# A change to a kernel

A Trainium2 kernel in Tile. Each change is traced through the code before it is run; then its result is given, and at the end why.

## The inputs

From the reference program:

~~~python
D_MODEL = 1024
BATCH = 1
SEQ = 256
DEPTH = 2
DEC_BATCH = 8
DEC_SEQ = 16
PAST_LEN = 512
CHUNK = 64
N_HEADS = 8
N_KV_HEADS = 2
HEAD_DIM = 64
GQA_GROUP = N_HEADS // N_KV_HEADS
ROT_DIM = HEAD_DIM // 4
ROPE_THETA = 500000.0
WINDOW = 128
WIN_CHUNKS = WINDOW // CHUNK
SSM_HEADS = 16
SSM_HEAD_DIM = 64
SSM_INNER = SSM_HEADS * SSM_HEAD_DIM
SSM_GROUPS = 2
SSM_STATE = 128
SSM_CHUNK = 64
CONV_WIDTH = 4
CONV_DIM = SSM_INNER + 2 * SSM_GROUPS * SSM_STATE
GM_WIDTH = 512
GM_GROUPS = 4
GM_GROUP_DIM = GM_WIDTH // GM_GROUPS
GM_CHUNK = 128
D_FF = 4 * D_MODEL
N_BRANCH = 3
Q_W = N_HEADS * HEAD_DIM
KV_W = N_KV_HEADS * HEAD_DIM
N_IN = Q_W + 2 * KV_W + SSM_INNER + CONV_DIM + SSM_HEADS + 2 * GM_WIDTH + N_BRANCH * D_MODEL
EPS = 1e-6
kernel_name = 'hybrid_streaming_encoder_step'
~~~

The reference program's inputs, by name, type and shape:

~~~text
x_prompt: float32 [1, 256, 1024]
x_sample: float32 [8, 16, 1024]
c_prompt: float32 [1, 1024]
c_sample: float32 [8, 1024]
cache_attn_k: float32 [2, 8, 128, 2, 64]
cache_attn_v: float32 [2, 8, 128, 2, 64]
state_ssm: float32 [2, 8, 16, 64, 128]
state_conv: float32 [2, 8, 3, 1536]
w_ada: float32 [2, 1024, 6144]
b_ada: float32 [2, 6144]
g_mix: float32 [2, 1024]
w_in: float32 [2, 1024, 7440]
sinks: float32 [2, 8]
conv_w: float32 [2, 4, 1536]
conv_b: float32 [2, 1536]
dt_bias: float32 [2, 16]
a_log: float32 [2, 16]
d_skip: float32 [2, 16]
ssm_norm_w: float32 [2, 1024]
gm_ln_g: float32 [2, 512]
gm_ln_b: float32 [2, 512]
gm_w_s: float32 [2, 4, 128, 128]
gm_b_s: float32 [2, 4, 128]
w_attn_o: float32 [2, 512, 1024]
w_ssm_o: float32 [2, 1024, 1024]
w_gm_o: float32 [2, 512, 1024]
w_out: float32 [2, 1024, 1024]
g_ff: float32 [2, 1024]
w_ff1: float32 [2, 1024, 4096]
w_ff2: float32 [2, 4096, 1024]
g_final: float32 [1024]
~~~

## The kernel

This version passes the check below.

~~~python
import math
from contextlib import ExitStack
import numpy as np
import concourse.bass as bass
import concourse.tile as tile
from concourse import mybir
from concourse._compat import with_exitstack
F32 = mybir.dt.float32
F32R = mybir.dt.float32r
AF = mybir.ActivationFunctionType
ALU = mybir.AluOpType
AX = mybir.AxisListType
L = 2
D = 1024
T = 384
NC = 10
TM = T + NC
NP = 256
KD = 8
U = 1024
UKV = 544
EPS = 1e-6
GC = math.sqrt(2.0 / math.pi)
NEG = -1e30
AHEAD = 1000
SPARE = [[12 + 6 * n for n in range(12)] + [83 + a * n for n in range(b)] for a, b in ((5, 12), (7, 4))]
def _layout(*fields):
    at, out = 0, {}
    for name, width in fields:
        out[name] = (at, width)
        at += width
    return out, at
SM, SMW = _layout(
    ("b_ada", 48), ("g_mix", 8), ("g_ff", 8), ("ssm_w", 8), ("conv_w", 48), ("conv_b", 12),
    ("dskip", 8), ("sink_s", 2), ("dt_bias", 16), ("a_log", 16), ("sinks", 8),
)
CN, CNW = _layout(
    ("ident", 128), ("t1", 128), ("t1s", 128), ("s1", 128), ("s1s", 128),
    ("sel", 8), ("cos", 24), ("sin", 24),
)
GM, GMW = _layout(("ln_g", 512), ("ln_b", 512), ("bs", 512), ("wp", 512), ("ws", 512))
GROUPS, NU = _layout(
    ("gu", 4), ("gv", 4), ("q", 4), ("xbc", 12), ("gm", 12), ("attn", 12), ("z", 8), ("ssm", 16), ("out", 8), ("ff1", 32), ("ff2", 32),
)
XBC = [0, 1, 2, 3, 8, 10, 4, 5, 6, 7, 9, 11]
ADA = [(k, 8 + k) for k in range(8)] + [(k, k + 1) for k in range(16, 24, 2)] + [(24 + k, 32 + k) for k in range(8)] + [(k, k + 1) for k in range(40, 48, 2)]
@with_exitstack
def trunk_kernel(ctx, tc, x_in, c_in, w_ada, sm_in, gf_in, cn_in, wst, wkv, gmc, kc_in, vc_in, hs_in, cs_in,
                 y_out, kp_out, vp_out, sp_out, ks_out, vs_out, ss_out, co_out, gv_out):
    nc = tc.nc
    pe, act, dve, pool, sp = nc.tensor, nc.scalar, nc.vector, nc.gpsimd, nc.sync
    cpool = ctx.enter_context(tc.tile_pool(name="cpool", bufs=1))
    wpool = ctx.enter_context(tc.tile_pool(name="wpool", bufs=1))
    pspool = ctx.enter_context(tc.tile_pool(name="pspool", bufs=1, space=bass.MemoryType.PSUM))
    ids = [0]
    def nm(s):
        ids[0] += 1
        return f"{s}{ids[0]}"
    def psum(tag, bufs):
        return pspool.tile([128, 512], F32, tag=tag, name=nm(tag), bufs=bufs)
    def acc():
        return psum("acc", 3)
    def mx():
        return psum("mx", 3)
    def yi():
        return psum("yi", 1)
    def yy():
        return psum("yy", 1)
    def mm(out, lhsT, rhs, start, stop):
        pe.matmul(out, lhsT, rhs, start=start, stop=stop, skip_group_check=True)
    def one(shape, name):
        return cpool.tile(list(shape), F32, name=name)
    sc = one([128, KD, 32], "sc")
    cn = one([128, CNW], "cn")
    sm = one([128, L, SMW], "sm")
    gfin = one([128, KD], "gfin")
    x = one([128, KD, T], "x")
    ones = one([128, 128], "ones")
    s1r = cpool.tile([128, 128], F32R, name="s1r")
    eps1 = one([128, 1], "eps1")
    eps4 = one([128, 1], "eps4")
    cpad = one([128, 2, 128], "cpad")
    sp.dma_start(out=sc, in_=c_in)
    for k in range(0, KD, 2):
        sp.dma_start(out=x[:, k:k + 2, :], in_=x_in[:, k:k + 2, :])
    sp.dma_start(out=cn, in_=cn_in)
    sp.dma_start(out=sm, in_=sm_in)
    pool.memset(ones, 1.0)
    pool.memset(eps1, EPS)
    pool.memset(eps4, 4.0 * EPS)
    pool.memset(cpad, 0.0)
    def const(name):
        o, w = CN[name]
        return cn[:, o:o + w]
    ident, t1, t1s, s1, s1s, sel = (const(n) for n in ("ident", "t1", "t1s", "s1", "s1s", "sel"))
    cos, sin = (const(n).rearrange("p (i d) -> p i d", i=3) for n in ("cos", "sin"))
    def small(l, name):
        o, w = SM[name]
        return sm[:, l, o:o + w]
    def transpose(out, in_):
        pe.transpose(out, in_, ident)
    def raw_tile():
        return wpool.tile([128, U], F32, tag="raw", name=nm("raw"), bufs=4)
    def hot():
        return tc.high_priority(offset=AHEAD)
    def split(raw, n, place=None, bufs=4):
        hi = (place or wpool).tile([128, U], F32R, tag="whi", name=nm("whi"), bufs=bufs)
        lo = (place or wpool).tile([128, U], F32R, tag="wlo", name=nm("wlo"), bufs=bufs)
        with hot():
            act.copy(hi[:, :n], raw[:, :n])
            dve.tensor_tensor(lo[:, :n], raw[:, :n], hi[:, :n].bitcast(F32), ALU.subtract)
        return hi[:, :n], lo[:, :n]
    class Stream:
        def __init__(self, l):
            self.l, self.at, self.n, self.ready, self.part = l, {}, 0, [], iter(())
        def unit(self, group, *place):
            if self.ready:
                return self.ready.pop(0)
            n = self.at.get(group, 0)
            self.at[group] = n + 1
            self.n += 1
            if self.n in SPARE[self.l]:
                self.part = ada(*flow[self.l].pop(0))
            next(self.part, None)
            r = raw_tile()
            sp.dma_start(out=r[:, :U], in_=wst[self.l, GROUPS[group][0] + n])
            return split(r, U, *place)
        def fetch(self, group):
            self.ready.append(self.unit(group))
    def f_block(out, w, acts, k0, nk, nk_all):
        whi, wlo = w
        for k in range(nk):
            a, b = whi[:, k * 128:(k + 1) * 128], wlo[:, k * 128:(k + 1) * 128]
            hi, lo = acts[k0 + k]
            mm(out, a, hi, k0 + k == 0, False)
            mm(out, a, lo, False, False)
            mm(out, b, hi, False, k0 + k == nk_all - 1)
    def f_blocks(outs, ws, acts):
        for k in range(KD):
            f_chunk(outs, ws, acts, k)
    def f_chunk(outs, ws, acts, k):
        c = slice(k * 128, (k + 1) * 128)
        hi, lo = acts[k]
        for out, (whi, wlo) in zip(outs, ws):
            mm(out, whi[:, c], hi, k == 0, False)
            mm(out, wlo[:, c], hi, False, False)
        for out, (whi, wlo) in zip(outs, ws):
            mm(out, whi[:, c], lo, False, k == KD - 1)
    def t_group(outs, units, n, kper, acts):
        k = 0
        for whi, wlo in units:
            for kk in range(kper):
                a, b = whi[:, kk * n:(kk + 1) * n], wlo[:, kk * n:(kk + 1) * n]
                hi, lo = acts[k]
                for i in range(3):
                    c = slice(i * 128, (i + 1) * 128)
                    mm(outs[i][:, :n], hi[:, c], a, k == 0, False)
                    mm(outs[i][:, :n], lo[:, c], a, False, False)
                    mm(outs[i][:, :n], hi[:, c], b, False, k == KD - 1)
                k += 1
    def bc(ap, shape, axis):
        return ap.unsqueeze(axis).to_broadcast(list(shape))
    def bt(ap):
        return bc(ap, (128, 8, 16), 2)
    def smp(ap):
        return ap.rearrange("p (b t) -> p b t", b=8)
    def to_hl(hi, lo, t):
        act.copy(hi, t)
        dve.tensor_tensor(lo, t, hi.bitcast(F32), ALU.subtract)
    mod = {}
    def ada(l, a, b, raws=raw_tile, bank=acc):
        if l not in mod:
            mod[l] = cpool.tile([128, 48, NC], F32, tag="mod", name=nm("mod"), bufs=2)
        w = [raws() for _ in range(2)]
        for u in range(2):
            sp.dma_start(out=w[u][:, :U], in_=w_ada[l, ADA.index((a, b)), u])
        yield
        p = bank()
        for u in range(2):
            for k in range(4):
                mm(p[32 * k:32 * k + 32, 0:256], sc[:, 4 * u + k, :], w[u][:, k * 256:(k + 1) * 256], u == 0, u == 1)
        s = ck()[:, 0:256]
        dve.tensor_copy(s, p[:, 0:256])
        yield
        for j in range(2):
            transpose(p[:, 256 + j * 128:384 + j * 128], s[:, j * 128:(j + 1) * 128])
        t = wpool.tile([128, 2, NC], F32, tag="adar", name=nm("adar"), bufs=2)
        dve.tensor_reduce(t, p[:, 256:512].rearrange("p (c k n) -> p c n k", c=2, k=4)[:, :, 0:NC], AX.X, ALU.add)
        two = slice(a, b + 1, b - a)
        dve.tensor_tensor(mod[l][:, two, :], t, bc(small(l, "b_ada")[:, two], (128, 2, NC), 2), ALU.add)
    def finish(step):
        for _ in step:
            pass
    flow = [[(0, *p) for p in ADA[8:]] + [(1, *p) for p in ADA[:8]], [(1, *p) for p in ADA[8:]]]
    def ck():
        return wpool.tile([128, T], F32, tag="ck", name=nm("ck"), bufs=4)
    class Norm:
        def __init__(self):
            self.n, self.parts = 0, []
        def add(self, ap, last_tanh=True):
            t = wpool.tile([128, T], F32, tag="sqa", name=nm("sqa"), bufs=1) if self.n == 0 else ck()
            if self.n < KD - 1:
                act.activation(t, ap, AF.Square)
            else:
                act.activation(t[:, :NP], ap[:, :NP], AF.Square)
                pool.tensor_tensor(t[:, NP:], ap[:, NP:], ap[:, NP:], ALU.mult)
            self.n += 1
            if self.n == 6 and last_tanh:
                act.activation(wpool.tile([128, 1], F32, tag="root", name=nm("root"), bufs=1), t[:, 0:1], AF.Sqrt)
            if 1 < self.n < KD:
                dve.tensor_tensor(self.parts[0], self.parts[0], t, ALU.add)
            else:
                self.parts.append(t)
        def rstd(self, eps):
            p = mx()
            v, r = p[:, 400:403], p[:, :T]
            for j, a in enumerate(self.parts):
                for i in range(3):
                    mm(v[:, i:i + 1], a[:, i * 128:(i + 1) * 128], ones[:, 0:1], j + i == 0, j + i == 3)
            d = wpool.tile([128, 3], F32, tag="sd", name=nm("sd"), bufs=2)
            act.activation(d, v, AF.Sqrt, bias=eps, scale=1.0 / D)
            dve.reciprocal(d, d)
            g = ck()
            for i in range(3):
                c = slice(i * 128, (i + 1) * 128)
                if i == 1:
                    act.mul(g[:, c], ident, d[:, i:i + 1])
                else:
                    dve.tensor_scalar(g[:, c], ident, d[:, i:i + 1], None, ALU.mult)
                mm(r[:, c], ones, g[:, c], True, True)
            return r
    def hchunks(width=T):
        return [
            (wpool.tile([128, TM], F32R, tag="hhi", name=nm("hhi"), bufs=KD)[:, :width],
             wpool.tile([128, TM], F32R, tag="hlo", name=nm("hlo"), bufs=KD)[:, :width])
            for _ in range(KD)
        ]
    def modulated(l, k, rstd, which, gname, out, place):
        hi, lo = out
        c = which * 24 + k
        shift, scale = mod[l][:, c, :], mod[l][:, c + 8, :]
        a = wpool.tile([128, NC], F32, tag="amod", name=nm("amod"), bufs=4)
        dve.tensor_scalar(a, scale, 1.0, small(l, gname)[:, k:k + 1], ALU.add, ALU.mult)
        t = place()[:, :T]
        dve.tensor_tensor(t, x[:, k, :], rstd, ALU.mult)
        s = smp(t[:, NP:])
        pool.tensor_tensor(s, s, bt(a[:, 1:9]), ALU.mult)
        pool.tensor_tensor(s, s, bt(shift[:, 1:9]), ALU.add)
        act.activation(hi[:, :NP], t[:, :NP], AF.Identity, bias=shift[:, 0:1], scale=a[:, 0:1])
        dve.tensor_scalar(t[:, :NP], t[:, :NP], a[:, 0:1], shift[:, 0:1], ALU.mult, ALU.add)
        act.copy(hi[:, NP:], t[:, NP:])
        dve.tensor_tensor(lo, t, hi.bitcast(F32), ALU.subtract)
    class Early:
        def __init__(self, l, which, gname, acts):
            self.l, self.which, self.gname, self.acts = l, which, gname, acts
        def add(self, k):
            hi, lo = self.acts[k]
            c = self.which * 24 + k
            a = wpool.tile([128, NC], F32, tag="amod", name=nm("amod"), bufs=4)
            dve.tensor_scalar(a, mod[self.l][:, c + 8, :], 1.0, small(self.l, self.gname)[:, k:k + 1], ALU.add, ALU.mult)
            s = wpool.tile([128, 128 + NC], F32, tag="rs", name=nm("rs"), bufs=2)
            pool.tensor_tensor(smp(s[:, 0:128]), smp(x[:, k, NP:]), bt(a[:, 1:9]), ALU.mult)
            pool.tensor_copy(s[:, 128:], mod[self.l][:, c, :])
            act.activation(hi[:, :NP], x[:, k, :NP], AF.Identity, scale=a[:, 0:1])
            act.copy(hi[:, NP:], s)
            dve.scalar_tensor_tensor(lo[:, :NP], x[:, k, :NP], a[:, 0:1], hi[:, :NP].bitcast(F32), ALU.mult, ALU.subtract)
            pool.tensor_tensor(lo[:, NP:], s, hi[:, NP:].bitcast(F32), ALU.subtract)
    def settle(p, rstd):
        t = ck()
        s = wpool.tile([128, NC], F32, tag="adat", name=nm("adat"), bufs=2)
        with hot():
            act.copy(s, p[:, T:TM])
            dve.tensor_tensor(t, p[:, :T], rstd, ALU.mult)
            dve.tensor_scalar(t[:, :NP], t[:, :NP], s[:, 0:1], None, ALU.add)
            pool.tensor_tensor(smp(t[:, NP:]), smp(t[:, NP:]), bt(s[:, 1:9]), ALU.add)
        return t
    def entry(l, norm, which, early, place, group):
        ws, ps = [streams[l].unit(group) for _ in range(2)], [mx() for _ in range(2)]
        f_blocks([p[:, :TM] for p in ps], ws, early.acts)
        with tc.high_priority(offset=2 * AHEAD):
            rstd = norm.rstd(eps1)
        rs = ck()
        act.copy(rs, rstd)
        h = hchunks()
        for k in range(KD):
            with tc.high_priority(offset=2 * AHEAD):
                modulated(l, k, rstd, which, early.gname, h[k], place)
        return h, [settle(p, rs) for p in ps]
    def residual(p, k, g):
        t = wpool.tile([128, 128 + NC], F32, tag="rs", name=nm("rs"), bufs=2)[:, 0:128]
        dve.tensor_tensor(smp(t), smp(p[:, NP:T]), bt(g[:, k, 1:9]), ALU.mult)
        dve.scalar_tensor_tensor(x[:, k, :NP], p[:, :NP], g[:, k, 0:1], x[:, k, :NP], ALU.mult, ALU.add)
        dve.tensor_tensor(x[:, k, NP:], x[:, k, NP:], t, ALU.add)
    th = ck()[:, 0:256].rearrange("p (k n) -> p k n", k=KD)
    act.activation(th, sc, AF.Tanh, scale=0.5)
    dve.scalar_tensor_tensor(sc, th, 1.0, sc, ALU.add, ALU.mult)
    dve.tensor_scalar(sc, sc, 0.5, None, ALU.mult)
    streams = [Stream(l) for l in range(L)]
    with tc.tile_pool(name="start", bufs=1) as start:
        def early():
            return start.tile([128, U], F32, tag="early", name=nm("early"), bufs=14)
        norm = Norm()
        for k in range(KD):
            norm.add(x[:, k, :])
        finish(ada(0, 0, 8, early, mx))
        rstd = norm.rstd(eps1)
        h0, first, ws = hchunks(), [acc(), acc(), acc(), yy()], []
        for k in range(KD):
            if k:
                finish(ada(0, k, 8 + k, early, mx))
            modulated(0, k, rstd, 0, "g_mix", h0[k], lambda: start.tile([128, T], F32, tag="h", name=nm("h"), bufs=6))
            if k > 1 and k < 6:
                ws.append(streams[0].unit("gu", start, 4))
            if k == 5:
                for j in range(k):
                    f_chunk([p[:, :T] for p in first], ws, h0, j)
            if k > 4:
                f_chunk([p[:, :T] for p in first], ws, h0, k)
    sp.dma_start(out=gfin, in_=gf_in)
    dve.tensor_copy(s1r, s1)
    def mixers(l, pa, st, h, first):
        def tm(dt=F32):
            return pa.tile([128, 512], dt, tag="tm", name=nm("tm"), bufs=14)
        def quad(dt=F32, width=T):
            return pa.tile([128, 4, TM], dt, tag="quad", name=nm("quad"), bufs=4)[:, :, :width]
        def wide(shape):
            return pa.tile([128, *shape], F32, tag="wide", name=nm("wide"), bufs=3)
        def tiny(shape):
            return pa.tile([128, *shape], F32, tag="tiny", name=nm("tiny"), bufs=8)
        def single(shape, name, dt=F32):
            return pa.tile([128, *shape], dt, tag=name, name=nm(name), bufs=1)
        cols = [slice(i * 128, (i + 1) * 128) for i in range(3)]
        def gelu2(out, p, n):
            a = tm()[:, :n]
            with hot():
                act.activation(a, p, AF.Square)
                dve.tensor_scalar(a, a, GC * 0.044715, GC, ALU.mult, ALU.add)
                dve.tensor_tensor(a, a, p, ALU.mult)
                act.activation(a, a, AF.Tanh)
                dve.scalar_tensor_tensor(out, a, 1.0, p, ALU.add, ALU.mult)
        u = quad()
        ps = [acc() for _ in range(4 - len(first))]
        f_blocks([p[:, :T] for p in ps], [st.unit("gu") for _ in ps], h)
        for c, p in enumerate(first + ps):
            gelu2(u[:, c], p[:, :T], T)
        outs = [mx() for _ in range(3)]
        t_group(outs, [st.unit("gv") for _ in range(4)], 512, 2, h)
        gml = [tm() for _ in range(5)]
        for n, t in enumerate(gml):
            sp.dma_start(out=t, in_=gmc[l, :, n * 512:(n + 1) * 512])
        lg, lb, gbs, wp, ws = gml
        for w, mk in ((wp, t1), (ws, t1s)):
            wv = w.rearrange("p (g t) -> p g t", g=4)
            pool.tensor_tensor(wv, wv, bc(mk, (128, 4, 128), 1), ALU.mult)
        vg = []
        for i in range(3):
            v = tm()
            gelu2(v, outs[i], 512)
            st6 = tiny((6,))
            mv = tiny((2,))
            dve.bn_stats(st6, v)
            dve.bn_aggr(mv, st6)
            vg.append((v, mv))
        for v, mv in vg:
            act.activation(mv[:, 1:2], mv[:, 1:2], AF.Sqrt, bias=eps4)
            dve.reciprocal(mv[:, 1:2], mv[:, 1:2])
            dve.tensor_scalar(v, v, mv[:, 0:1], mv[:, 1:2], ALU.subtract, ALU.mult)
            pool.tensor_tensor(v, v, lg, ALU.mult)
            pool.tensor_tensor(v, v, lb, ALU.add)
        sp.dma_start(out=gv_out[l], in_=vg[2][0])
        outs = [acc() for _ in range(3)]
        units = []
        for n in range(4):
            r = raw_tile()
            sp.dma_start(out=r[:, :UKV], in_=wkv[l, n])
            units.append(split(r, UKV))
        t_group(outs, units, 272, 2, h)
        kv = single((3, 272), "kv")
        for i in range(3):
            with hot():
                act.copy(kv[:, i, :], outs[i][:, :272])
        dt, dta = single((3, 16), "dt"), single((3, 16), "dta")
        nega, raw, e, z, z2 = tiny((16,)), tiny((3, 16)), tiny((3, 16)), tiny((3, 16)), tiny((3, 16))
        act.activation(nega, small(l, "a_log"), AF.Exp)
        dve.tensor_tensor(raw, kv[:, :, 256:272], bc(small(l, "dt_bias"), (128, 3, 16), 1), ALU.add)
        dve.scalar_tensor_tensor(e, raw, -1.0, raw, ALU.mult, ALU.min)
        act.activation(e, e, AF.Exp)
        dve.tensor_scalar(z, e, 2.0, None, ALU.add)
        dve.reciprocal(z, z)
        dve.tensor_tensor(z, z, e, ALU.mult)
        dve.tensor_tensor(z2, z, z, ALU.mult)
        dve.tensor_scalar(e, z2, 1.0 / 15, None, ALU.mult)
        for n in (13, 11, 9, 7, 5, 3):
            dve.scalar_tensor_tensor(e, e, 1.0 / n, z2, ALU.add, ALU.mult)
        dve.scalar_tensor_tensor(e, e, 1.0, z, ALU.add, ALU.mult)
        dve.tensor_scalar(raw, raw, 0.0, None, ALU.max)
        dve.scalar_tensor_tensor(dt, e, 2.0, raw, ALU.mult, ALU.add)
        dve.scalar_tensor_tensor(dta, dt, -1.0, bc(nega, (128, 3, 16), 1), ALU.mult, ALU.mult)
        dtr = single((2, 3, 16), "dtr", F32R)
        to_hl(dtr[:, 0], dtr[:, 1], dta)
        dsel = single((144,), "dsel")
        dve.tensor_tensor(
            dsel[:, 0:128].rearrange("p (b h) -> p b h", b=8), bc(dta[:, 2], (128, 8, 16), 1), bc(sel, (128, 8, 16), 2), ALU.mult)
        dve.tensor_copy(dsel[:, 128:144], dta[:, 1])
        outs = [mx() for _ in range(3)]
        t_group(outs, [st.unit("q") for _ in range(4)], 512, 2, h)
        qs = [tm() for _ in range(3)]
        for i in range(3):
            with hot():
                act.mul(qs[i], outs[i], 0.125)
        def rope(src, heads, i):
            v = src.rearrange("p (h d) -> p h d", d=64)
            x1, x2 = v[:, :, 0:8], v[:, :, 8:16]
            c, s = bc(cos[:, i], (128, heads, 8), 1), bc(sin[:, i], (128, heads, 8), 1)
            t = [pa.tile([128, 8, 8], F32, tag="rt", name=nm("rt"), bufs=4) for _ in range(4)]
            for dst, a, b in zip(t, (x1, x2, x2, x1), (c, s, c, s)):
                pool.tensor_tensor(dst[:, :heads], a, b, ALU.mult)
            pool.tensor_tensor(x1, t[0][:, :heads], t[1][:, :heads], ALU.subtract)
            pool.tensor_tensor(x2, t[2][:, :heads], t[3][:, :heads], ALU.add)
        for i in range(3):
            rope(kv[:, i, 0:128], 2, i)
        for i in range(3):
            rope(qs[i], 8, i)
        for (ko, vo), i in zip(((kp_out, vp_out), (ks_out, vs_out)), (1, 2)):
            sp.dma_start(out=ko[l], in_=kv[:, i, 0:128])
            sp.dma_start(out=vo[l], in_=kv[:, i, 128:256])
        ex = single((240,), "ex")
        ecum = [ex[:, i * 16:i * 16 + 16] for i in range(3)]
        erest = [ex[:, 48 + i * 16:64 + i * 16] for i in range(3)]
        decb = ex[:, 96:224].rearrange("p (b h) -> p b h", b=8)
        etot = ex[:, 224:240]
        def sums():
            p = mx()
            two = dta[:, 0:2].rearrange("p i h -> p (i h)")
            for o, w, r in ((0, t1, two), (32, t1s, dta[:, 2]), (48, s1, two), (80, s1s, dta[:, 2]), (96, ones, dsel)):
                mm(p[:, o:o + r.shape[1]], w, r, True, True)
            act.activation(ex, p[:, 0:240], AF.Exp)
        qT = wide((4, NP))
        qTs = tm().rearrange("p (b g q) -> p b g q", b=8, g=4)
        kT = single((T,), "kT")
        def turn_k():
            p = mx()
            for i in range(3):
                transpose(p[:, cols[i]], kv[:, i, 0:128])
            act.copy(kT, p[:, :T])
        def turn_q(i):
            p = mx()
            for g in range(4):
                transpose(p[:, g * 128:(g + 1) * 128], qs[i][:, g * 128:(g + 1) * 128])
            if i < 2:
                act.copy(qT[:, :, cols[i]], p.rearrange("p (g t) -> p g t", g=4))
            else:
                act.copy(qTs.rearrange("p b g q -> p g b q"), p.rearrange("p (g b q) -> p g b q", g=4, b=8))
        ghi, glo = quad(F32R), quad(F32R)
        gm = [(ghi[:, g], glo[:, g]) for g in range(4)]
        def mix(i):
            gb = gbs.rearrange("p (g t) -> p g t", g=4)
            w = ws if i == 2 else wp
            p = mx()
            for g in range(4):
                c = slice(g * 128, (g + 1) * 128)
                mm(p[:, c], vg[i][0][:, c], w[:, c], True, True)
            t = tm()
            tv = t.rearrange("p (g t) -> p g t", g=4)
            if i < 2:
                dve.tensor_tensor(t, p, gbs, ALU.add)
            else:
                dve.tensor_tensor(
                    t.rearrange("p (g b q) -> p g b q", g=4, b=8), p.rearrange("p (g b q) -> p g b q", g=4, b=8),
                    bc(gb[:, :, 0:16], (128, 4, 8, 16), 2), ALU.add)
            dve.scalar_tensor_tensor(tv, u[:, :, cols[i]], 0.5, tv, ALU.mult, ALU.mult)
            to_hl(ghi[:, :, cols[i]], glo[:, :, cols[i]], tv)
        ahi, alo = quad(F32R), quad(F32R)
        def softmax_rows(pt, n, sink, e):
            m, den, es = tiny((4,)), tiny((4,)), tiny((4,))
            dve.tensor_reduce(m[:, :n], pt, AX.X, ALU.max)
            dve.tensor_tensor(m[:, :n], m[:, :n], sink, ALU.max)
            dve.tensor_scalar(m[:, :n], m[:, :n], -1.0, None, ALU.mult)
            dve.tensor_tensor(es[:, :n], m[:, :n], sink, ALU.add)
            act.activation(es[:, :n], es[:, :n], AF.Exp)
            for g in range(n):
                act.activation(e[:, g], pt[:, g], AF.Exp, bias=m[:, g:g + 1], accum_out=den[:, g:g + 1])
            dve.tensor_tensor(den[:, :n], den[:, :n], es[:, :n], ALU.add)
            dve.reciprocal(den[:, :n], den[:, :n])
            return den[:, :n]
        def scores(i, g0, ng, nk):
            pk = [mx().rearrange("p (g k) -> p g k", g=ng) for _ in range(2)]
            for kh in range(2):
                r = slice(64 * kh, 64 * kh + 64)
                for g in range(ng):
                    mm(pk[kh][:, g], qT[r, g0 + g, cols[i]], kT[r, 0:nk], True, True)
            es = []
            for kh in range(2):
                dve.memset(pk[kh][0:64, :, nk - 64:nk], NEG)
                if i == 1:
                    dve.memset(pk[kh][64:128, :, 0:64], NEG)
                e = tm().rearrange("p (g k) -> p g k", g=ng)
                den = softmax_rows(pk[kh], ng, small(l, "sinks")[:, kh * 4 + g0:kh * 4 + g0 + ng], e)
                pool.tensor_tensor(e, e, bc(den, (128, ng, nk), 2), ALU.mult)
                es.append(e)
            return es
        def turn_p(i, ng, es, kh):
            pts = []
            for kt in range(i + 1):
                p = mx()
                for g in range(ng):
                    transpose(p[:, g * 128:(g + 1) * 128], es[kh][:, g, kt * 128:(kt + 1) * 128])
                pt = tm()
                act.copy(pt[:, :ng * 128], p[:, :ng * 128])
                pts.append(pt)
            return pts
        def values(i, ng, po, kh, pts):
            for kt, pt in enumerate(pts):
                mm(po[64 * kh:64 * kh + 64, :ng * 128], kv[:, kt, 128 + 64 * kh:192 + 64 * kh], pt[:, :ng * 128],
                   kt == 0, kt == i)
        def attended(i, g0, ng, po):
            pv = po[:, :ng * 128].rearrange("p (g t) -> p g t", g=ng)
            act.copy(ahi[:, g0:g0 + ng, cols[i]], pv)
            dve.tensor_tensor(alo[:, g0:g0 + ng, cols[i]], pv, ahi[:, g0:g0 + ng, cols[i]].bitcast(F32), ALU.subtract)
        def attn_sample():
            kc, vc = wide((8, 144)), wide((8, 128))
            sp.dma_start(out=kc[:, :, 0:128], in_=kc_in[l])
            sp.dma_start(out=vc, in_=vc_in[l])
            pool.tensor_copy(kc[:, :, 128:144], smp(kT[:, NP:]))
            pcs, pns = [tm() for _ in range(2)], [tm() for _ in range(2)]
            for kh in range(2):
                pool.memset(pns[kh], 0.0)
            for hf in range(2):
                pk = [mx()[:, 0:288].rearrange("p (r k) -> p r k", r=2) for _ in range(2)]
                for kh in range(2):
                    w = slice(64 * kh, 64 * kh + 64)
                    for r in range(2):
                        for b2 in range(2):
                            b = (hf * 2 + r) * 2 + b2
                            mm(pk[kh][64 * b2:64 * b2 + 64, r], qTs[w, b].rearrange("p g q -> p (g q)"), kc[w, b], True, True)
                for kh in range(2):
                    e = tm()[:, 0:288].rearrange("p (r k) -> p r k", r=2)
                    den = softmax_rows(pk[kh], 2, small(l, "sink_s")[:, kh:kh + 1].to_broadcast([128, 2]), e)
                    pc = pcs[kh].rearrange("p (r k) -> p r k", r=4)[:, hf * 2:hf * 2 + 2]
                    pool.tensor_tensor(pc, e[:, :, 0:128], bc(den, (128, 2, 128), 2), ALU.mult)
                    for b2 in range(2):
                        w = slice(64 * b2, 64 * b2 + 64)
                        for r in range(2):
                            pr = hf * 2 + r
                            o = pr * 128 + (2 * pr + b2) * 16
                            dve.tensor_scalar(pns[kh][w, o:o + 16], e[w, r, 128:144], den[w, r:r + 1], None, ALU.mult)
                yield
            po = yi()
            for kh in range(2):
                w = slice(64 * kh, 64 * kh + 64)
                pts = []
                for src in (pns[kh], pcs[kh]):
                    p = mx()
                    for r in range(4):
                        transpose(p[:, r * 128:(r + 1) * 128], src[:, r * 128:(r + 1) * 128])
                    pt = tm()
                    act.copy(pt, p)
                    pts.append(pt)
                yield
                mm(po[w, :], kv[:, 2, 128 + 64 * kh:192 + 64 * kh], pts[0], True, False)
                for b in range(8):
                    c = slice(b * 64, (b + 1) * 64)
                    mm(po[w, c], vc[:, b, w], pts[1][:, c], False, True)
            pv = po.rearrange("p (b g q) -> p g b q", b=8, g=4)
            for g in range(4):
                o = smp(ahi[:, g, NP:])
                act.copy(o, pv[:, g])
                dve.tensor_tensor(smp(alo[:, g, NP:]), pv[:, g], o.bitcast(F32), ALU.subtract)
        attn = [(ahi[:, g], alo[:, g]) for g in range(4)]
        cst, cout = single((12, 8, 3), "cst"), single((12, 9, 3), "cout")
        sp.dma_start(out=cst, in_=cs_in[l])
        cwh = single((60,), "cwh")
        o = SM["conv_w"][0]
        dve.tensor_scalar(cwh, sm[:, l, o:o + 60], 0.5, None, ALU.mult)
        cw, cb = cwh[:, 0:48].rearrange("p (c i) -> p c i", c=12), cwh[:, 48:60]
        xs = {}
        def conv(c):
            side()
            p = acc()
            f_block(p[:, :T], st.unit("xbc"), h, 0, KD, KD)
            xp = tm()[:, 0:411]
            xsm = xp[:, 259:411].rearrange("p (b t) -> p b t", b=8)
            pool.memset(xp[:, 0:3], 0.0)
            pool.tensor_copy(xsm[:, :, 0:3], cst[:, c])
            with hot():
                act.copy(xp[:, 3:259], p[:, :NP])
                act.copy(xsm[:, :, 3:19], smp(p[:, NP:T]))
            pool.tensor_copy(cout[:, c, 0, :], xp[:, 256:259])
            pool.tensor_copy(cout[:, c, 1:9, :], xsm[:, :, 16:19])
            y = tm()
            n = slice(0, 408)
            act.activation(y[:, n], xp[:, n], AF.Identity, bias=cb[:, c:c + 1], scale=cw[:, c, 0:1])
            for i in range(1, 4):
                dve.scalar_tensor_tensor(y[:, n], xp[:, i:i + 408], cw[:, c, i:i + 1], y[:, n], ALU.mult, ALU.add)
            act.activation(xp[:, n], y[:, n], AF.Tanh)
            q = pa.tile([128, T], F32, tag="xs" if c < 8 else "bc", name=nm("xs"), bufs=8 if c < 8 else 4)
            dve.scalar_tensor_tensor(q[:, :NP], xp[:, :NP], 1.0, y[:, :NP], ALU.add, ALU.mult)
            ths, ys = (a[:, 259:411].rearrange("p (b t) -> p b t", b=8)[:, :, 0:16] for a in (xp, y))
            dve.scalar_tensor_tensor(smp(q[:, NP:]), ths, 1.0, ys, ALU.add, ALU.mult)
            xs[c] = q
        def heads(ap):
            return ap.rearrange("p (h d) -> p h d", h=8)
        def hb_(ap):
            return bc(ap, (128, 8, 64), 2)
        def ssd(g):
            Bf, Cf = xs[8 + g], xs[10 + g]
            hs = slice(8 * g, 8 * g + 8)
            half = slice(g * 512, (g + 1) * 512)
            bts = single((3, 128), "bts")
            p = mx()
            for i in range(3):
                transpose(p[:, cols[i]], Bf[:, cols[i]])
            act.copy(bts, p[:, :T].rearrange("p (i n) -> p i n", i=3))
            btr = single((2, 128), "btr", F32R)
            to_hl(btr[:, 0], btr[:, 1], bts[:, 2])
            for q in range(2):
                o = cpad[:, q].rearrange("p (r q t) -> p r q t", r=4, q=2)[:, :, q]
                pool.tensor_copy(o, Cf[:, NP:].rearrange("p (r q t) -> p r q t", r=4, q=2)[:, :, q])
            cbm = single((3, 128), "cbm")
            p = mx()
            for i in range(3):
                mm(p[:, cols[i]], Bf[:, cols[i]], Cf[:, cols[i]], True, True)
            dve.tensor_tensor(cbm[:, 0:2], p[:, 0:256].rearrange("p (i n) -> p i n", i=2), bc(t1, (128, 2, 128), 1), ALU.mult)
            dve.tensor_tensor(cbm[:, 2], p[:, 256:384], t1s, ALU.mult)
            xdt, xde = [], []
            def scaled(i):
                p = mx()
                for c in range(4):
                    transpose(p[:, c * 128:(c + 1) * 128], xs[4 * g + c][:, cols[i]])
                a, b = tm(), tm()
                dve.tensor_tensor(heads(a), heads(p), hb_(dt[:, i, hs]), ALU.mult)
                pool.tensor_tensor(heads(b), heads(a), hb_(erest[i][:, hs]), ALU.mult)
                xdt.append(a)
                xde.append(b)
            scaled(0)
            yield
            scaled(1)
            scaled(2)
            s0, sl = tm(), tm()
            p = mx()
            mm(p, bts[:, 0], xde[0], True, True)
            act.copy(s0, p)
            yield
            p = mx()
            mm(p, bts[:, 1], xde[1], True, True)
            pool.tensor_tensor(heads(sl), heads(s0), hb_(etot[:, hs]), ALU.mult)
            dve.tensor_tensor(sl, sl, p, ALU.add)
            sp.dma_start(out=sp_out[l, :, half], in_=sl)
            yin = {1: tm()}
            p = mx()
            mm(p, Cf[:, 128:256], s0, True, True)
            dve.tensor_tensor(heads(yin[1]), heads(p), hb_(ecum[1][:, hs]), ALU.mult)
            xr = [tm(F32R) for _ in range(2)]
            to_hl(xr[0], xr[1], xde[2])
            def decay(hq, i):
                h0 = 8 * g + 4 * hq
                rs = [tm(F32R).rearrange("p (h t) -> p h t", h=4) for _ in range(2)]
                for j, e in enumerate((pool, dve)):
                    e.tensor_tensor(
                        rs[j], bc(t1, (128, 4, 128), 1), bc(dtr[:, j, i, h0:h0 + 4].bitcast(F32), (128, 4, 128), 2), ALU.mult)
                return rs
            def mask(hq, i, rs):
                p = mx()
                for j in range(2):
                    mm(p, s1r, rs[j].rearrange("p h t -> p (h t)"), j == 0, j == 1)
                m = tm().rearrange("p (h t) -> p h t", h=4)
                act.activation(m, p.rearrange("p (h t) -> p h t", h=4), AF.Exp)
                dve.tensor_tensor(m, m, bc(cbm[:, i], (128, 4, 128), 1), ALU.mult)
                return m
            def within(hq, i, m):
                p = yy()
                yb = [p[:, c * 128:(c + 1) * 128] for c in range(2)]
                for c in range(2):
                    for hh in range(2):
                        o = (4 * hq + 2 * c + hh) * 64
                        mm(yb[c][64 * hh:64 * hh + 64], xdt[i][:, o:o + 64], m[:, 2 * c + hh], c == 0, i == 0)
                if i:
                    for c in range(2):
                        o = (2 * hq + c) * 128
                        mm(yb[c], yin[i][:, o:o + 128], ident, False, True)
                for c in range(2):
                    k = 4 * g + 2 * hq + c
                    y = xs[k][:, cols[i]]
                    dve.scalar_tensor_tensor(y, y, small(l, "dskip")[:, k:k + 1], yb[c], ALU.mult, ALU.add)
            py = yi()
            def sample(n, b, hb):
                r = slice(32 * (b // 2), 32 * (b // 2) + 32)
                hn = tm()
                mm(py[r, :], cpad[:, b % 2, r], hb, n < 4, n >= 4)
                bm = pa.tile([128, 2, 128], F32R, tag="bm", name=nm("bm"), bufs=2)
                dve.tensor_scalar(bm, btr.bitcast(F32), sel[:, b:b + 1], None, ALU.mult)
                p = mx()
                mm(p, bm[:, 0], xr[0], True, False)
                mm(p, bm[:, 0], xr[1], False, False)
                mm(p, bm[:, 1], xr[0], False, True)
                pool.tensor_tensor(heads(hn), heads(hb), hb_(decb[:, b, hs]), ALU.mult)
                dve.tensor_tensor(hn, hn, p, ALU.add)
                sp.dma_start(out=ss_out[l, :, b, half], in_=hn)
            def state(b):
                hb = tm()
                sp.dma_start(out=hb, in_=hs_in[l, :, b, half])
                return hb
            todo = [(0, 0), (1, 0), (0, 1), (1, 1), (0, 2), (1, 2)]
            order = (0, 2, 4, 6, 1, 3, 5, 7)
            hb, rs, m = state(order[0]), decay(*todo[0]), None
            yield
            for n, b in enumerate(order):
                if n < 7:
                    nxt = state(order[n + 1])
                if m is not None:
                    within(*todo[n - 1], m)
                    m = None
                if n < 4:
                    m = mask(*todo[n], rs)
                    if n < 3:
                        rs = decay(*todo[n + 1])
                sample(n, b, hb)
                hb = nxt
                yield
            yin[2] = tm()
            dve.tensor_tensor(heads(yin[2]), heads(py), hb_(ecum[2][:, hs]), ALU.mult)
            ms = [mask(*a, decay(*a)) for a in todo[4:]]
            yield
            for a, m in zip(todo[4:], ms):
                within(*a, m)
        def chores():
            yield
            sums()
            turn_k()
            mix(0)
            yield
            turn_q(0)
            mix(1)
            yield
            a = (0, 0, 4, 128)
            es = scores(*a)
            turn_q(1)
            mix(2)
            yield
            pts = [turn_p(0, 4, es, kh)for kh in range(2)]
            turn_q(2)
            yield
            po = yi()
            for kh in range(2):
                values(0, 4, po, kh, pts[kh])
            attended(0, 0, 4, po)
            for g0 in (0, 2):
                es = scores(1, g0, 2, 256)
                yield
                po = yi()
                pts = turn_p(1, 2, es, 0)
                yield
                values(1, 2, po, 0, pts)
                pts = turn_p(1, 2, es, 1)
                yield
                values(1, 2, po, 1, pts)
                attended(1, g0, 2, po)
            yield from attn_sample()
            yield from ssd(0)
            yield from ssd(1)
        work = chores()
        def side():
            next(work, None)
        for c in XBC:
            conv(c)
        sp.dma_start(out=co_out[l], in_=cout)
        mgt = [wide((3, T)) for _ in range(3)]
        mg = [mgt[k // 3][:, k % 3] for k in range(KD)]
        def gate(group):
            side()
            p = acc()
            f_block(p[:, :T], st.unit(group), h, 0, KD, KD)
            t = ck()
            with hot():
                act.activation(t, p[:, :T], AF.Tanh, scale=0.5)
            return t
        def half_branch(group, acts, first):
            for n in range(0, KD, 2):
                gs = [gate(group), gate(group)]
                side()
                whi, wlo = st.unit(group)
                for j in range(2):
                    p = acc()
                    f_block(p[:, :T], (whi[:, j * 512:(j + 1) * 512], wlo[:, j * 512:(j + 1) * 512]), acts, 0, 4, 4)
                    o = mg[n + j] if first else gs[j]
                    with hot():
                        dve.scalar_tensor_tensor(o, gs[j], 1.0, p[:, :T], ALU.add, ALU.mult)
                    if not first:
                        pool.tensor_tensor(mg[n + j], mg[n + j], o, ALU.add)
        half_branch("gm", gm, True)
        half_branch("attn", attn, False)
        sq = Norm()
        sh, sl = [quad(F32R), quad(F32R)], [quad(F32R), quad(F32R)]
        ssm = [(sh[c // 4][:, c % 4], sl[c // 4][:, c % 4]) for c in range(KD)]
        for c in range(KD):
            side()
            p = acc()
            f_block(p[:, :T], st.unit("z"), h, 0, KD, KD)
            t = ck()
            with hot():
                act.activation(t, p[:, :T], AF.Tanh, scale=0.5)
                dve.scalar_tensor_tensor(t, t, 1.0, p[:, :T], ALU.add, ALU.mult)
            if c == 4:
                for _ in work:
                    pass
            dve.tensor_tensor(xs[c], xs[c], t, ALU.mult)
            sq.add(xs[c], False)
            w = small(l, "ssm_w")[:, c:c + 1]
            act.mul(ssm[c][0], xs[c], w)
            dve.scalar_tensor_tensor(ssm[c][1], xs[c], w, ssm[c][0].bitcast(F32), ALU.mult, ALU.subtract)
        rs = tm()[:, :T]
        act.copy(rs, sq.rstd(eps4))
        gs = [gate("ssm") for _ in range(2)]
        m2 = hchunks()
        for n in range(KD):
            g = gs.pop(0)
            p = acc()
            f_block(p[:, :T], st.unit("ssm"), ssm, 0, KD, KD)
            if n < KD - 2:
                gs.append(gate("ssm"))
            with hot():
                dve.scalar_tensor_tensor(g, g, 1.0, p[:, :T], ALU.add, ALU.mult)
            pool.tensor_tensor(g, g, rs, ALU.mult)
            dve.tensor_tensor(mg[n], mg[n], g, ALU.add)
            to_hl(m2[n][0], m2[n][1], mg[n])
        gh = cpool.tile([128, KD, NC], F32, tag="gh", name=nm("gh"), bufs=1)
        dve.tensor_scalar(gh, mod[l][:, 16:24, :], 0.5, None, ALU.mult)
        norm = Norm()
        xh, xl = [[quad(F32R, TM) for _ in range(2)] for _ in range(2)]
        early = Early(l, 1, "g_ff", [(xh[k // 4][:, k % 4], xl[k // 4][:, k % 4]) for k in range(KD)])
        for n in range(KD):
            p = acc()
            f_block(p[:, :T], st.unit("out"), m2, 0, KD, KD)
            residual(p, n, gh)
            norm.add(x[:, n, :])
            early.add(n)
        return norm, early
    def mlp(l, pb, st, h, first):
        f = []
        ps = [acc() for _ in range(2)]
        f_blocks([p[:, :T] for p in ps], [st.unit("ff1") for _ in ps], h)
        ps = first + ps
        for n in range(32):
            if n < 4:
                p = ps[n]
            else:
                p = acc()
                f_block(p[:, :T], st.unit("ff1"), h, 0, KD, KD)
            t = ck()
            act.activation(t, p[:, :T], AF.Relu)
            dve.tensor_tensor(t, t, t, ALU.mult)
            hi = pb.tile([128, T], F32R, tag="fhi", name=nm("fhi"), bufs=32)
            lo = pb.tile([128, T], F32R, tag="flo", name=nm("flo"), bufs=32)
            to_hl(hi, lo, t)
            f.append((hi, lo))
        norm = Norm()
        early = Early(1, 0, "g_mix", hchunks(TM)) if not l else None
        for n in range(KD):
            p = acc()
            for q in range(4):
                f_block(p[:, :T], st.unit("ff2"), f, q * 8, 8, 32)
            residual(p, n, mod[l][:, 40:48, :])
            norm.add(x[:, n, :])
            if not l:
                early.add(n)
        return norm, early
    for l in range(L):
        with tc.tile_pool(name=f"pa{l}", bufs=1, reuse_waits="tile") as pa:
            if l:
                h0, first = entry(l, norm, 0, early, lambda: pa.tile([128, 512], F32, tag="tm", name=nm("tm"), bufs=14), "gu")
            norm, early = mixers(l, pa, streams[l], h0, first)
        with tc.tile_pool(name=f"pb{l}", bufs=1, reuse_waits="tile") as pb:
            h, first = entry(l, norm, 1, early, ck, "ff1")
            norm, early = mlp(l, pb, streams[l], h, first)
    rstd = norm.rstd(eps1)
    for k in range(KD):
        dve.scalar_tensor_tensor(x[:, k, :], x[:, k, :], gfin[:, k:k + 1], rstd, ALU.mult, ALU.mult)
        sp.dma_start(out=y_out[:, k, :], in_=x[:, k, :])
def _blocks(w):
    l, k, n = w.shape
    return w.reshape(l, k // 128, 128, n // 128, 128).transpose(0, 3, 2, 1, 4).reshape(l, n // 128, 128, k)
def _rows(w, per):
    l, k, n = w.shape
    return w.reshape(l, k // 128 // per, per, 128, n).transpose(0, 1, 3, 2, 4).reshape(l, k // 128 // per, 128, per * n)
def _pairs(w):
    b = _blocks(w)
    l, n, p, k = b.shape
    return b.reshape(l, n // 2, 2, p, k).transpose(0, 1, 3, 2, 4).reshape(l, n // 2, p, 2 * k)
def _host(i):
    f = np.float32
    ins = {k: np.asarray(v) for k, v in i.items()}
    xa = np.concatenate([ins["x_prompt"][0], ins["x_sample"].reshape(128, D)])
    o = {"x": xa.T.reshape(KD, 128, T).transpose(1, 0, 2)}
    c = np.zeros((D, 32), f)
    c[:, 0] = ins["c_prompt"][0]
    c[:, 1:9] = ins["c_sample"].T
    o["c"] = c.reshape(KD, 128, 32).transpose(1, 0, 2)
    wa = ins["w_ada"].reshape(L, 2, 4, 128, 48, 128)
    o["w_ada"] = np.stack([wa[:, :, :, :, list(p)].transpose(0, 1, 3, 2, 4, 5).reshape(L, 2, 128, U) for p in ADA], axis=1)
    def cols(v):
        return v.reshape(L, -1, 128).transpose(0, 2, 1)
    def rep(v):
        return np.broadcast_to(v[:, None, :], (L, 128, v.shape[-1]))
    sinks = ins["sinks"]
    srow = np.arange(128) % 64 // 16
    s = {
        "b_ada": cols(ins["b_ada"]), "g_mix": cols(ins["g_mix"]), "g_ff": cols(ins["g_ff"]), "ssm_w": cols(ins["ssm_norm_w"]),
        "conv_w": ins["conv_w"].reshape(L, 4, 12, 128).transpose(0, 3, 2, 1).reshape(L, 128, 48),
        "conv_b": cols(ins["conv_b"]), "dskip": cols(np.repeat(ins["d_skip"], 64, axis=1)),
        "sink_s": np.stack([sinks[:, k * 4 + srow] for k in range(2)], axis=2),
        "dt_bias": rep(ins["dt_bias"]), "a_log": rep(ins["a_log"]), "sinks": rep(sinks),
    }
    o["sm"] = np.concatenate([s[n] for n in SM], axis=2).transpose(1, 0, 2)
    o["gf"] = ins["g_final"].reshape(KD, 128).T
    a = np.arange(128)
    same = a[:, None] // 16 == a[None, :] // 16
    le, gt = a[:, None] <= a[None, :], a[:, None] > a[None, :]
    pos = np.stack([a, a + 128, 512 + a % 16], axis=1).astype(f)
    inv = (f(500000.0) ** (-np.arange(8, dtype=f) * f(2.0 / 16))).astype(f)
    ang = (pos[:, :, None] * inv).astype(f).astype(np.float64)
    k = {
        "ident": np.eye(128), "t1": le, "t1s": le & same, "s1": gt, "s1s": gt & same,
        "sel": a[:, None] // 16 == np.arange(8),
        "cos": np.cos(ang).reshape(128, 24), "sin": np.sin(ang).reshape(128, 24),
    }
    o["cn"] = np.concatenate([k[n].astype(f) for n in CN], axis=1)
    w = ins["w_in"]
    q = w[:, :, 0:512].reshape(L, D, 2, 4, 64).transpose(0, 1, 3, 2, 4).reshape(L, D, 512)
    o["wkv"] = _rows(np.concatenate([w[:, :, 512:768], w[:, :, 3328:3344]], axis=2), 2)
    xbc = _blocks(w[:, :, 1792:3328])[:, XBC]
    gates = _blocks(w[:, :, 4368:7440])
    wo = ins["w_attn_o"].reshape(L, 2, 4, 64, D).transpose(0, 2, 1, 3, 4).reshape(L, 512, D)
    ao, go, so = _pairs(wo), _pairs(ins["w_gm_o"]), _blocks(ins["w_ssm_o"])
    def half(g, b):
        out = []
        for n in range(4):
            out += [g[:, 2 * n], g[:, 2 * n + 1], b[:, n]]
        return np.stack(out, axis=1)
    gs = gates[:, 8:16]
    ss = np.stack([gs[:, 0], gs[:, 1]] + [a[:, n] for k in range(6) for a, n in ((so, k), (gs, k + 2))] + [so[:, 6], so[:, 7]], axis=1)
    ff2 = ins["w_ff2"].reshape(L, 4, 8, 128, 8, 128).transpose(0, 4, 1, 3, 2, 5).reshape(L, 32, 128, U)
    g = {
        "gu": _blocks(w[:, :, 3344:3856]), "gv": _rows(w[:, :, 3856:4368], 2), "q": _rows(q, 2), "xbc": xbc,
        "gm": half(gates[:, 16:24], go), "attn": half(gates[:, 0:8], ao), "z": _blocks(w[:, :, 768:1792]), "ssm": ss,
        "out": _blocks(ins["w_out"]), "ff1": _blocks(ins["w_ff1"]), "ff2": ff2,
    }
    o["wst"] = np.concatenate([g[n] for n in GROUPS], axis=1)
    gw = ins["gm_w_s"]
    wp = gw.transpose(0, 3, 1, 2).reshape(L, 128, 512)
    wsm = np.zeros((L, 128, 4, 128), f)
    for b in range(8):
        r = slice(b * 16, b * 16 + 16)
        wsm[:, r, :, r] = gw[:, :, 0:16, 0:16].transpose(0, 3, 1, 2)
    o["gmc"] = np.concatenate([rep(ins["gm_ln_g"]), rep(ins["gm_ln_b"]), rep(ins["gm_b_s"].reshape(L, 512)), wp, wsm.reshape(L, 128, 512)], axis=2)
    o["kc"] = ins["cache_attn_k"].reshape(L, 8, 128, 128).transpose(0, 3, 1, 2)
    o["vc"] = ins["cache_attn_v"].reshape(L, 8, 128, 128).transpose(0, 2, 1, 3)
    o["hs"] = ins["state_ssm"].reshape(L, 8, 1024, 128).transpose(0, 3, 1, 2)
    o["cs"] = ins["state_conv"].reshape(L, 8, 3, 12, 128).transpose(0, 4, 3, 1, 2)
    return o
_INS = ["x", "c", "w_ada", "sm", "gf", "cn", "wst", "wkv", "gmc", "kc", "vc", "hs", "cs"]
_OUTS = [
    ("y", (128, KD, T)), ("kp", (L, 128, 128)), ("vp", (L, 128, 128)), ("sp", (L, 128, 1024)),
    ("ks", (L, 128, 128)), ("vs", (L, 128, 128)), ("ss", (L, 128, 8, 1024)), ("co", (L, 128, 12, 9, 3)), ("gv", (L, 128, 512)),
]
def kernel(**inputs):
    import concourse.bacc as _bacc
    from concourse.bass_utils import run_bass_kernel_spmd as _run
    nc = _bacc.Bacc("TRN2", target_bir_lowering=False, num_devices=1)
    host = _host(inputs)
    arrays, args = {}, []
    for name in _INS:
        a = np.ascontiguousarray(host[name])
        arrays[f"in_{name}_dram"] = a
        args.append(nc.dram_tensor(f"in_{name}_dram", a.shape, F32, kind="ExternalInput").ap())
    for name, shape in _OUTS:
        args.append(nc.dram_tensor(f"out_{name}_dram", shape, F32, kind="ExternalOutput").ap())
    with tile.TileContext(nc) as tc:
        trunk_kernel(tc, *args)
    r = _run(nc, [arrays], core_ids=[0])
    g = {name: np.asarray(r.results[0][f"out_{name}_dram"]) for name, _ in _OUTS}
    y = g["y"].transpose(2, 1, 0).reshape(T, D)
    sp = g["sp"].transpose(0, 2, 1).reshape(L, 1, 16, 64, 128)
    ss = g["ss"].transpose(0, 2, 3, 1).reshape(L, 8, 16, 64, 128)
    co = g["co"].transpose(0, 3, 4, 2, 1).reshape(L, 9, 3, 1536)
    kv = [g[n].reshape(L, 1, 128, 2, 64) for n in ("kp", "vp")]
    ks = [g[n].reshape(L, 8, 16, 2, 64) for n in ("ks", "vs")]
    out = (
        y[:NP].reshape(1, NP, D), y[NP:].reshape(8, 16, D), kv[0], kv[1], sp, co[:, 0:1],
        ks[0], ks[1], ss, co[:, 1:9], g["gv"].reshape(L, 8, 16, 512),
    )
    return tuple(np.ascontiguousarray(v) for v in out)
~~~

## The check

Each version is built for the chip and then run in the instruction-level simulator with its race detector on. The run must end, and the outputs must be finite and agree with the reference within bounds. A version can fail by a data race, a semaphore race, a deadlock, NaN or inf, wrong values, a read of memory that it has not written, or a refusal by the build. The simulator fills memory that was never written with NaN and refuses most reads of bytes that still belong to an earlier tile. Tile gives a tile its slot at its first write; tiles of one tag take their slots in the order in which the code first writes them, while other ready work may be reordered; a deadlock over slots is found when the kernel is built.

## Change 1, to the kernel above

~~~diff
--- before.py
+++ after.py
@@ -275,10 +275,13 @@
             pool.tensor_tensor(smp(t[:, NP:]), smp(t[:, NP:]), bt(s[:, 1:9]), ALU.add)
         return t
     def entry(l, norm, which, early, place, group):
-        ws, ps = [streams[l].unit(group) for _ in range(2)], [mx() for _ in range(2)]
-        f_blocks([p[:, :TM] for p in ps], ws, early.acts)
+        ps = [yi(), yy(), mx(), mx()]
+        outs = [p[:, :TM] for p in ps]
+        f_blocks(outs[:2], [streams[l].unit(group) for _ in range(2)], early.acts)
         with tc.high_priority(offset=2 * AHEAD):
             rstd = norm.rstd(eps1)
+        for out in outs[2:]:
+            f_block(out, streams[l].unit(group), early.acts, 0, KD, KD)
         rs = ck()
         act.copy(rs, rstd)
         h = hchunks()
@@ -841,7 +844,7 @@
         f_blocks([p[:, :T] for p in ps], [st.unit("ff1") for _ in ps], h)
         ps = first + ps
         for n in range(32):
-            if n < 4:
+            if n < 6:
                 p = ps[n]
             else:
                 p = acc()
~~~

### Trace

1. Hunk 1, `entry`: the two `mx()` banks become `ps = [yi(), yy(), mx(), mx()]`. Two units run before `norm.rstd`, and two more run through `f_block` after it. `settle` now runs four times. Touched: PSUM tags `yi`, `yy`, `mx`, `acc`; tags `raw`, `whi`, `wlo`; tags `ck`, `adat`; unit counters. Hunk 2, `mlp`: `if n < 6` replaces `n < 4`, so `ps = first + ps` is indexed 0..5.

2. Index counts. In `mlp`, `first` holds 4 and `ps` adds 2 `acc`, making 6, and `ps[n]` covers n = 0..5. ff1 units: 4 in `entry`, 2 in `mlp`, then 26 for n = 6..31, total 32, in block order. In `mixers` for l = 1, `range(4 - len(first))` is empty. `f_blocks([], [], h)` then loops over empty zips, and all four "gu" units were used in `entry`. The weights match.

3. PSUM slots. The first write to `mx` is rstd's `p` (the two earlier blocks go to `yi` and `yy`), then the two `f_block` outputs: 3 tiles on 3 slots. `yi` and `yy` have one slot each, and their earlier tiles are read out before this point, in `mixers` or, for l = 1, which = 0, by `settle` in the previous `entry`. Outputs are 394 fp32 columns, 1576 bytes, inside the 2 KiB bank that the Trainium skill's PSUM page sets as a matmul's limit. `f_block` starts at `k0 + k == 0`, with each group alone in its bank. This closes.

4. Unit counters. Units before ff1: 4+4+4+12+12+12+8+16+8 = 80, so `entry` takes 81..84. 83 is in SPARE, so unit 83 starts an `ada`. Unit 84 runs its matmuls into an `acc` bank and writes `s = ck()`. The transposes come at unit 85, in `mlp`. The modulation columns made here are 40 and 41, read only at the ff2 residual. No early read, but one more `ck` tile is placed inside `entry`.

5. Does tag `ck`, with `bufs=4`, hold what `entry` now keeps? For l = 0, which = 1, the first writes in code order are: rstd's `g`; ada's `s`; `rs` by `act.copy(rs, rstd)`; eight `t = place()[:, :T]` with `place` = `ck`; then four `t = ck()` in `settle`, called t1..t4.
   - `g` ends with rstd's matmuls.
   - Each modulated `t` ends with its `lo` subtraction.
   - `s` ends with the transposes at unit 85, which need no new `ck`, so they may be scheduled ahead and are not counted against the change.
   - `rs` is read by `dve.tensor_tensor(t, p[:, :T], rstd, ALU.mult)` in every `settle`, t4 included.

6. Who reads t1..t3? In `mlp`, `p = ps[n]`, then `t = ck()` and `act.activation(t, p[:, :T], AF.Relu)`. Reading t1 therefore first writes a new `ck` tile, r0. The code writes r0 after t4, and tiles of one tag get slots in that order.

7. By hand on 4 slots: rs takes one, t1 the second, t2 the third, t3 the fourth (s gone at best). t4 needs a slot:
   - rs frees only after t4's own multiply, which is the instruction waiting for the slot.
   - t1 frees only after the Relu that writes r0, which is queued behind t4.
   - t2 and t3 wait on later Relus in the same way.

   Five tiles must be live at once on four slots, and no reordering helps. In the old code rs, t1 and t2 made three, leaving room for r0.

8. Does the same bind for l = 1, which = 0? There t1 is read by `gelu2`, whose scratch is `tm` and whose output is `u`. t1 can be released without a new `ck`, so t4 could follow. That entry comes after the blocked one anyway.

9. Remaining tags. `adat` has 2 slots, and each `s` dies inside its own `settle`. `raw` has 4: unit 83 takes two for the ada and one for the unit, and the ada matmuls at unit 84 release theirs. `whi` and `wlo` rotate as the matmuls finish. Nothing there holds a cycle by itself. The operands (Vector and Scalar engines reading PSUM, GpSimd only SBUF) are legal.

10. Weighing: indices, weights and PSUM banks hold. The `ck` shortage in the first ff1 `entry` is certain on every schedule and appears when slots are assigned, before any value is computed. The forecast is a deadlock over `ck` slots, found when the kernel is built.

Verdict before the run: it deadlocks (chance of passing: 3 in 100).

### Result

The version deadlocked.

~~~text
DeadlockException: Deadlock detected!
Tile ck1032_5179 (needed by I-5182, InstTensorTensor from kernel.py::273) is waiting for a slot of tag 'ck' of pool 'wpool' (bufs=4); all of that tag's slots are held by ck1026_5161, ck1028_5167, ck1030_5173, ck993_5063.
Tile acc1068_5332 (needed by I-5343, InstMatmult from kernel.py::70) is waiting for a slot of tag 'acc' of pool 'pspool' (bufs=3); all of that tag's slots are held by acc1034_5185, acc1035_5186, acc1061_5294.
Tile whi1103_5507 (needed by I-5509, InstTensorCopy from kernel.py::110) is waiting for a slot of tag 'whi' of pool 'wpool' (bufs=4); all of that tag's slots are held by whi1072_5339, whi1081_5388, whi1089_5431, whi1096_5469.
Tile raw1110_5544 (needed by I-5546, InstDMACopy from kernel.py::176) is waiting for a slot of tag 'raw' of pool 'wpool' (bufs=4); all of that tag's slots are held by raw1069_5333, raw1070_5334, raw1102_5505, raw1109_5543.
If the tiles on a line above must be live at the same time, raise bufs= for their tag or give some of them another tag.
  line 980, in kernel: with tile.TileContext(nc) as tc:
~~~

## Trying a fix

Steps 5 to 7 found it: `ck1032_5179` is t4, held out by ck993 (`rs`) and ck1026, ck1028, ck1030 (t1 to t3). A repair must move `rs` off `ck` and remove r0's need for a slot; more `ck` buffers would crowd SBUF beside `pa`.

~~~diff
--- before.py
+++ after.py
@@ -283,5 +283,5 @@
         for out in outs[2:]:
             f_block(out, streams[l].unit(group), early.acts, 0, KD, KD)
-        rs = ck()
+        rs = wpool.tile([128, T], F32, tag="sqa", name=nm("sqa"), bufs=1)
         act.copy(rs, rstd)
         h = hchunks()
@@ -850,5 +850,5 @@
                 p = acc()
                 f_block(p[:, :T], st.unit("ff1"), h, 0, KD, KD)
-            t = ck()
+            t = p if n < 4 else ck()
             act.activation(t, p[:, :T], AF.Relu)
             dve.tensor_tensor(t, t, t, ALU.mult)
~~~

`rs` reuses the `sqa` slot, whose tile is last read by the matmuls in `rstd`; the next `Norm` starts long after the last `settle`. t1 to t4 then fill four `ck` slots, and the Relu in place lets t1 go without r0. SBUF use does not grow. The risk is that ada's `s` delays t4, but its transposes need no `ck` slot, and the message shows `s` already released. A hidden second cycle is possible but unlikely. Chance of passing: 90 in 100.

The patched version passed the check.

The run confirms that the two hunks together cure the deadlock, with every block of the change kept; neither hunk was tested alone, and nothing was run on a chip. "A repair must move `rs` off `ck`" is too strong: placing t1 to t4 under another tag, such as one in `pb`, would also break the cycle, SBUF space allowing (not run).

## Why change 1 failed

The deciding rule, stated under "The check", is that tiles of one tag are first written, and so get their slots, in code order. The kernel before the change settled two blocks: `rs` and two results make three live tiles, and after the last result's multiply has released `rs`, two results and the first Relu tile again make three, within the `bufs=4` of `ck`. The Relu in place matters: with `rs` moved off `ck`, four results alone fill the tag, and would leave a separate first Relu tile without a slot (not run).

On a chip. The build stops while the instructions are being ordered, so no program exists and nothing reaches a chip.

The trace in hindsight. The forecast was right. Step 7 decided it, on the release order that step 6 set out. Steps 2 and 4 recount correctly: 32 ff1 units, 80 units before them, an `ada` for columns 40 and 41 at unit 83. Step 5's decision to leave ada's `s` out of the count is borne out, since no such tile is among the holders. The patched version passed with four `settle` calls in every `entry`, layer 1 included, but with `rs` off `ck`. Step 8's view that the layer 1 `entry` would not bind with `rs` on `ck` therefore remains not run. No second fault showed.

To carry over. When a change makes a list of tiles eagerly for a later consumer that writes into the same tag, make two counts against `bufs`: those tiles with any operand of that tag read through the last one, and those tiles with the consumer's first tile. An operand released by the last of those tiles need not be live together with the consumer's first tile. Check also whether each release depends on a tile that comes later in the tag's order.
